# A change to a kernel

A Trainium2 kernel in Tile for eight cores. Each change is traced through the code before it is run; then its result is given, and at the end why.

## The inputs

From the reference program:

~~~python
D_MODEL = 1024
BATCH = 1
SEQ = 512
DEPTH = 2
CHUNK = 64
N_META = 16
WINDOW = 128
WINDOW_CHUNKS = WINDOW // CHUNK
HEAD_DIM = 64
ATTN_WIDTH = D_MODEL // 2
N_Q_HEADS = ATTN_WIDTH // HEAD_DIM
N_KV_HEADS = max(1, N_Q_HEADS // 4)
GQA_GROUP = N_Q_HEADS // N_KV_HEADS
KV_WIDTH = N_KV_HEADS * HEAD_DIM
ROPE_THETA = 10000.0
POOL_WIDTH = D_MODEL - ATTN_WIDTH
POOL_SIZES = (2, 4, 8, 16)
N_POOL_GROUPS = len(POOL_SIZES)
POOL_GROUP = POOL_WIDTH // N_POOL_GROUPS
IN_WIDTH = ATTN_WIDTH + 2 * KV_WIDTH + POOL_WIDTH
MIX_WIDTH = ATTN_WIDTH + POOL_WIDTH
D_FF = ((8 * D_MODEL // 3 + 127) // 128) * 128
CONV_WIDTH = 3
EPS = 1e-6
NEG_INF = -1e30
kernel_name = "hymba_swa_sink_pool_convffn"
_drawn_inputs = setup_float32
def setup_float32(seed: int = 0) -> dict:
    key = jax.random.key(0)
    ks = jax.random.split(key, 17)
    def nrm(k, shape, scale):
        return scale * jax.random.normal(k, shape, jnp.float32)
    return {
        "x": nrm(ks[0], (BATCH, SEQ, D_MODEL), 1.0),
        "meta_tokens": nrm(ks[1], (N_META, D_MODEL), 1.0),
        "attn_norm_g": 1.0 + nrm(ks[2], (DEPTH, D_MODEL), 0.02),
        "w_in": nrm(ks[3], (DEPTH, D_MODEL, IN_WIDTH), D_MODEL ** -0.5),
        "q_norm_g": 1.0 + nrm(ks[4], (DEPTH, HEAD_DIM), 0.02),
        "k_norm_g": 1.0 + nrm(ks[5], (DEPTH, HEAD_DIM), 0.02),
        "sinks": nrm(ks[6], (DEPTH, N_Q_HEADS), 0.5),
        "w_pool": nrm(ks[7], (DEPTH, N_POOL_GROUPS, POOL_GROUP, POOL_GROUP), POOL_GROUP ** -0.5),
        "pool_scale": 1.0 + nrm(ks[8], (DEPTH, POOL_WIDTH), 0.02),
        "w_out": nrm(ks[9], (DEPTH, MIX_WIDTH, D_MODEL), MIX_WIDTH ** -0.5),
        "ffn_norm_g": 1.0 + nrm(ks[10], (DEPTH, D_MODEL), 0.02),
        "w_gate": nrm(ks[11], (DEPTH, D_MODEL, D_FF), D_MODEL ** -0.5),
        "w_up": nrm(ks[12], (DEPTH, D_MODEL, D_FF), D_MODEL ** -0.5),
        "conv_w": nrm(ks[13], (DEPTH, CONV_WIDTH, D_FF), CONV_WIDTH ** -0.5),
        "conv_b": nrm(ks[14], (DEPTH, D_FF), 0.01),
        "w_down": nrm(ks[15], (DEPTH, D_FF, D_MODEL), D_FF ** -0.5),
    }
def setup_float32(seed=0):
    import zlib
    import numpy as np
    out = dict(_drawn_inputs(seed))
    spreads = {}
    factors = {'attn_norm_g': 3.397,
     'q_norm_g': 8.0,
     'k_norm_g': 8.0,
     'sinks': 8.0,
     'pool_scale': 3.806,
     'ffn_norm_g': 2.938,
     'conv_b': 8.0}
    for name, (base, spread) in spreads.items():
        noise = np.random.default_rng([zlib.crc32(name.encode()), seed]).standard_normal(out[name].shape)
        drawn = base * np.exp(spread * noise) if base else spread * noise
        out[name] = __import__('jax').numpy.asarray(drawn.astype(out[name].dtype))
    for name, factor in factors.items():
        out[name] = (out[name] * factor).astype(out[name].dtype)
    return out
def setup_inputs():
    return {k: jnp.asarray(v).astype(jnp.bfloat16) for k, v in setup_float32(0).items()}
~~~

## The kernel

This version passes the check below. Parts that the changes do not touch are left out, as marked.

~~~python
import numpy as np
import ml_dtypes
from concourse import mybir
import concourse.bass as bass
F32 = mybir.dt.float32
BF = mybir.dt.bfloat16
ACT = mybir.ActivationFunctionType
ALU = mybir.AluOpType
AX = mybir.AxisListType
G8 = [list(range(8))]
CORES = ("core_a", "core_b", "hbm")
DEPTH, D, T, OWN, META, HID = 2, 1024, 80, 64, 16, 352
# ... lines 13 to 21 left out
        "conv_w": (None, None, CORES),
        "conv_b": (None, CORES),
    }
def _tables():
    bf = ml_dtypes.bfloat16
    inv = 1.0 / (10000.0 ** (np.arange(0, 64, 2, dtype=np.float64) / 64))
# ... lines 28 to 35 stand in the diff
        sgn = np.where((np.arange(128) % 64) < 32, -1.0, 1.0)[:, None]
        rope[c, :, 0] = np.cos(ang)
        rope[c, :, 1] = np.sin(ang) * sgn
        for g, w in enumerate(POOLS):
            for t in range(T):
                p = pos[t]
                lo = max(0, p - w + 1)
                n = p - lo + 1
                for s in range(lo, p + 1):
                    if t >= 64:
                        amat[c, 64 + s, g, t] += 1.0 / n
                    elif s >= 16 + 64 * c:
                        amat[c, s - 16 - 64 * c, g, t] += 1.0 / n
# ... lines 49 to 53 left out
    perm = np.zeros((128, 128), np.float32)
    blk = np.zeros((128, 128), np.float32)
# ... lines 56 to 63 left out
    return sel.astype(bf), rope, amat.astype(bf), ahalo.astype(bf), mask.astype(bf), perm, blk.astype(bf), np.eye(128, dtype=np.float32)
def kernel(tc, ins, outs):
    nc = tc.nc
    out = outs[0]
    sel_t, rope_t, a_t, ah_t, mask_t, perm_t, blk_t, eye_t = [nc.inline_tensor(a, name=f"tab{i}") for i, a in enumerate(_tables())]
    eyeb_t = nc.inline_tensor(np.eye(128).astype(ml_dtypes.bfloat16), name="tabeyeb")
    import contextlib
    with contextlib.ExitStack() as es:
        cst = es.enter_context(tc.sbuf_pool(name="cst", bufs=1))
        wts = es.enter_context(tc.sbuf_pool(name="wts", bufs=1))
        wk = es.enter_context(tc.sbuf_pool(name="wk", bufs=2))
        wk1 = es.enter_context(tc.sbuf_pool(name="wk1", bufs=1))
        psp = es.enter_context(tc.psum_pool(name="psp", bufs=8))
        def ps(shape, dt=F32):
            n = 1
            for s in shape[1:]:
                n *= s
            full = psp.tile([128, 512], F32, name="ps")
            ap = full[:] if dt == F32 else full[:].bitcast(dt)
            ap = ap[0:shape[0], 0:n]
            if len(shape) == 3:
                ap = ap.rearrange("p (a b) -> p a b", b=shape[2])
            elif len(shape) == 4:
                ap = ap.rearrange("p (a b c) -> p a b c", b=shape[2], c=shape[3])
            return ap
        mm = nc.tensor.matmul
        V, S, P = nc.vector, nc.scalar, nc.gpsimd
# ... lines 91 to 93 left out
        def after(dma, gate):
            tc.add_manual_dep(dma.ins, gate.ins.name, SYNC, reason="load order")
        def bc(ap, shape):
            return ap.to_broadcast(shape)
        xt = cst.tile([T, D], BF, name="xt")
        eyeb = cst.tile([128, 128], BF, name="eyeb")
        stg = cst.tile([22, 128], BF, name="stg")
# ... lines 101 to 116 stand in the diff
                win=wts.tile([128, 8, 768], BF, name=f"win{l}"),
                wq=wts.tile([128, 8, 4, 2, 64], BF, name=f"wq{l}"),
                wout=wts.tile([128, 8, D], BF, name=f"wout{l}"),
                wpool=wts.tile([128, 4, 128], BF, name=f"wpool{l}"),
                wg=wts.tile([128, 8, HID], BF, name=f"wg{l}"),
                wu=wts.tile([128, 8, HID], BF, name=f"wu{l}"),
                wd=wts.tile([128, 3, D], BF, name=f"wd{l}"),
            ))
# ... lines 125 to 131 stand in the diff
        sel = cst.tile([8, 5, 128], BF, name="sel")
        def ld_kv(l, ks):
            src = ins["w_in"][l].rearrange("(k p) c -> p k c", p=128)
            return nc.sync.dma_start(out=W[l]["win"][:, ks, 0:256], in_=src[:, ks, 512:768])
        def ld_u(l, ks):
            src = ins["w_in"][l].rearrange("(k p) c -> p k c", p=128)
            return nc.sync.dma_start(out=W[l]["win"][:, ks, 256:768], in_=src[:, ks, 768:1280])
        QT = []
        def ld_q(l, ks):
            src = ins["w_in"][l].rearrange("(k p) c -> p k c", p=128)
# ... lines 142 to 145 left out
        def cp_q(l, half, eng):
            ks = slice(4 * half, 4 * half + 4)
            for a in range(2):
                dst = W[l]["wq"][:, ks, :, a, :]
                src = QT[2 * l + half][:, :, 256 * a:256 * a + 256].rearrange("p k (s d) -> p k s d", d=64)
                if eng is S:
                    S.activation(dst, src, ACT.Copy)
                else:
                    eng.tensor_copy(dst, src)
        def ld_wpool(l):
            return nc.sync.dma_start(out=W[l]["wpool"][:], in_=ins["w_pool"][l].rearrange("g c d -> c g d"))
        def ld_wout_hi(l):
            wo = ins["w_out"][l]
            return [nc.sync.dma_start(out=W[l]["wout"][:, k:k + 2, :], in_=wo[128 * k:128 * k + 256, :].rearrange("(k p) c -> p k c", p=128))
                    for k in (4, 6)]
        def ld_wout_lo(l):
            wo = ins["w_out"][l]
            return [nc.sync.dma_start(out=W[l]["wout"][64 * a:64 * a + 64, 0:4, :],
                                      in_=wo[256 * a:256 * a + 256, :].rearrange("(s d) c -> d s c", d=64)) for a in range(2)]
        def ld_gu(l):
            return [nc.sync.dma_start(out=W[l][n][:], in_=ins[s][l].rearrange("(k p) c -> p k c", p=128))
                    for n, s in (("wg", "w_gate"), ("wu", "w_up"))]
        def ld_d(l):
# ... lines 169 to 179 stand in the diff
        P.dma_start(out=sel[:], in_=sel_t[:, :, :])
        P.dma_start(out=mrow[:], in_=mask_t[bass.ds(pidP, 1)].rearrange("o p t -> (o p) t"))
        P.dma_start(out=amat[:], in_=a_t[bass.ds(pidP, 1)].rearrange("o p a t -> (o p) a t"))
        P.dma_start(out=ahal[:], in_=ah_t[bass.ds(pidP, 1)].rearrange("o p a t -> (o p) a t"))
        P.dma_start(out=stb[16:24, :], in_=ins["pool_scale"].rearrange("l (k p) -> (l k) p", p=128))
        P.dma_start(out=stb[0:16, :], in_=ins["ffn_norm_g"].rearrange("l (k p) -> (l k) p", p=128))
        for b in range(3):
            P.dma_start(out=stb[24 + 6 * b:30 + 6 * b, 0:HT[b]],
                        in_=ins["conv_w"].rearrange("l i h -> (l i) h")[:, 128 * b:128 * b + HT[b]])
            P.dma_start(out=stb[42 + 2 * b:44 + 2 * b, 0:HT[b]], in_=ins["conv_b"][:, 128 * b:128 * b + HT[b]])
        ld_u(0, K0)
        ld_u(0, K1)
        ld_wpool(0)
        ones = cst.tile([128, 128], BF, name="ones")
        V.memset(ones[:], 1.0)
        onesd = cst.tile([128, 128], BF, name="onesd")
        V.memset(onesd[:], 1.0 / 128)
        pm = cst.tile([128, T], BF, name="pm")
# ... lines 198 to 209 stand in the diff
            xp = ps([128, 4, T], BF)
            for k in range(4):
                kk = half * 4 + k
                nc.tensor.transpose(xp[:, k, :], xt[:, kk * 128:kk * 128 + 128], eyeb[0:T, 0:T])
            xps.append(xp)
        stp = ps([128, 22], BF)
        nc.tensor.transpose(stp, stg[:], eyeb[0:22, 0:22])
        vec = cst.tile([128, 22], F32, name="vec")
        V.tensor_copy(h[:, 0:4, :], xps[0])
        V.tensor_copy(vec[:], stp)
        S.activation(h[:, 4:8, :], xps[1], ACT.Copy)
        qg = cst.tile([128, 2], F32, name="qg")
        snt = cst.tile([8, 2], BF, name="snt")
        nsnk = cst.tile([128, 5, 2], F32, name="nsnk")
        vecb = cst.tile([128, 48], F32, name="vecb")
        def late_consts():
            V.tensor_scalar(qg[:], vec[:, 16:18], 0.125, None, op0=ALU.mult)
            V.tensor_copy(snt[:], vec[0:8, 20:22])
            snp = ps([128, 5, 2])
            for j in range(5):
                mm(snp[:, j, :], lhsT=sel[:, j, :], rhs=snt[:], start=True, stop=True)
            V.tensor_scalar(nsnk[:], snp, -1.0, None, op0=ALU.mult)
        def late_vecb():
# ... lines 233 to 243 stand in the diff
                V.tensor_tensor(lo[:, ks, :], hg[:, ks, :], hi[:, ks, :], ALU.subtract)
        def rms_tiles():
# ... lines 246 to 257 stand in the diff
            kp = ps([128, T])
            qp = ps([128, 4, T])
            ms = ps([128, T])
            mst = ps([T, 1])
            def kmm(src, k, first, end):
                mm(kp, lhsT=w["win"][:, k, 0:128], rhs=src[:, k, :], start=first, stop=end)
            def qmm(src, k, first, end):
# ... lines 265 to 294 stand in the diff
            mm(msk, lhsT=blk[:], rhs=sqk[:], start=True, stop=False)
            mm(msk, lhsT=onesd[:], rhs=et[:], start=False, stop=True)
            fk = wk1.tile([128, T], F32, name="fk")
            S.activation(fk[:], msk, ACT.Ln)
# ... lines 299 to 346 stand in the diff
                iv = cc.remote_dma_broadcast_einops(vall[:, 1:9, :], vs[0:64, :], remote_sem=cc.sems[0], repeat="R p f -> S p R f")
                iu = cc.remote_dma_broadcast_einops(uall[:, 1:9, :], us[48:64, :], remote_sem=cc.sems[1], repeat="R p f -> S p R f")
                cc.wait_inc(cc.sems[2], ik, acquire=[kall[:]])
                cc.wait_inc(cc.sems[0], iv, acquire=[vall[:]])
                cc.wait_inc(cc.sems[1], iu, acquire=[uall[:]])
            if l == 0:
                d = ld_wout_hi(0)
                after(d[0], kfi)
                d = ld_wout_lo(0)
                after(d[0], usi)
# ... lines 357 to 391 stand in the diff
            expj(1)
            S.activation(df[:], df[:], ACT.Exp)
# ... lines 394 to 412 stand in the diff
            pt2 = ps([64, 4, 128], BF)
            pts = wk1.tile([T, 5, 128], BF, name="pts")
            pts2 = wk1.tile([64, 4, 128], BF, name="pts2")
# ... lines 416 to 457 stand in the diff
            for hf in range(2):
                ks = slice(4 * hf, 4 * hf + 4)
                V.tensor_tensor(h2[:, ks, :], h[:, ks, :], ops[hf], ALU.add)
                S.activation(sq2[:, ks, :], h2[:, ks, :], ACT.Square)
                for k in range(4 * hf, 4 * hf + 4):
                    mm(ms2, lhsT=ones[:], rhs=sq2[:, k, :], start=(k == 0), stop=(k == 7))
            for hf in range(2):
                ks = slice(4 * hf, 4 * hf + 4)
# ... lines 466 to 471 stand in the diff
            S.preload_act_table_set("gelu_and_others")
            xh = [wk1.tile([128, 4, 64], BF, name=f"xh{i}") for i in range(2)]
            xm = wk1.tile([128, 8, META], BF, name="xm")
            xall = [wk1.tile([128, 8, 256], BF, name=f"xall{i}") for i in range(2)]
            for i in range(2):
                V.tensor_tensor(xh[i][:], hg2[:, 4 * i:4 * i + 4, 0:64], bc(r2[:, 0:64].unsqueeze(1), [128, 4, 64]), ALU.mult)
            xmi = V.tensor_tensor(xm[:], hg2[:, :, 64:80], bc(r2[:, 64:80].unsqueeze(1), [128, 8, META]), ALU.mult)
            with tc.collective(replica_groups=G8, shared_outs=[xall[0][:], xall[1][:]], sems=2) as cc:
                inc = [cc.remote_dma_broadcast_einops(xall[i][:], xh[i][:].rearrange("p k t -> p (k t)"), remote_sem=cc.sems[i],
                                                      repeat="R p f -> S p R f") for i in range(2)]
                for i in range(2):
                    cc.wait_inc(cc.sems[i], inc[i], acquire=[xall[i][:]])
            if not last:
# ... lines 485 to 490 stand in the diff
                n = HT[j % 3]
                cs = slice(128 * (j % 3), 128 * (j % 3) + n)
                xv = xall[i][:].rearrange("p r (k t) -> p k r t", k=4)
                r = None
                for k in range(4):
                    r = mm(gps[j][0:n, :], lhsT=wt[:, 4 * i + k, cs], rhs=xv[:, k], start=(i == 0 and k == 0), stop=(i == 1 and k == 3))
                return r
            cw = lambda j, i: vecb[0:HT[j], 24 + 6 * j + 3 * l + i:25 + 6 * j + 3 * l + i]
            cb = lambda j: vecb[0:HT[j], 42 + 2 * j + l:43 + 2 * j + l]
            mps = ps([128, 6, META])
            for j in range(3 if last else 6):
                wt = w["wg"] if j < 3 else w["wu"]
                n = HT[j % 3]
# ... lines 504 to 509 stand in the diff
            for j in (1, 2):
                n = HT[j]
                for i in range(3):
                    V.tensor_scalar(dg[0:n, j - 1, i, 0:n], eyeb[0:n, 0:n], cw(j, i), None, op0=ALU.mult)
            hid = wk1.tile([128, 3, 528], BF, name="hid")
            if not last:
                cm = wk1.tile([128, 3, META], F32, name="cm")
                gm = wk1.tile([128, 3, META], F32, name="gm")
                for j in range(3):
                    n = HT[j]
                    V.tensor_scalar(cm[0:n, j, :], gat[0:n, j, 0:16], cw(j, 0), cb(j), op0=ALU.mult, op1=ALU.add)
                    V.scalar_tensor_tensor(cm[0:n, j, :], gat[0:n, j, 1:17], cw(j, 1), cm[0:n, j, :], op0=ALU.mult, op1=ALU.add)
                    V.scalar_tensor_tensor(cm[0:n, j, :], gat[0:n, j, 2:18], cw(j, 2), cm[0:n, j, :], op0=ALU.mult, op1=ALU.add)
                S.activation(gm[:, 0:2, :], cm[:, 0:2, :], ACT.Gelu)
                S.activation(gm[0:96, 2, :], cm[0:96, 2, :], ACT.Gelu)
                V.tensor_tensor(hid[:, 0:2, 0:16], gm[:, 0:2, :], mps[:, 3:5, :], ALU.mult)
                V.tensor_tensor(hid[0:96, 2, 0:16], gm[0:96, 2, :], mps[0:96, 5, :], ALU.mult)
                cp_q(1, 0, V)
            for j in range(6):
                gi = gmm(j, 0)
                if j == 1 and not last:
                    ym = wk1.tile([128, 8, META], BF, name="ym")
                    ymr = wk1.tile([128, 8, 128], BF, name="ymr")
                    ymp = ps([128, 8, META])
                    for m in range(8):
                        for jj in range(3):
# ... lines 536 to 541 stand in the diff
            c1 = wk1.tile([128, 512], F32, name="c1")
            cps = [None, None, None]
            def evac(j):
                S.activation(gat[0:HT[j], j, 18:530], gps[j][0:HT[j], :], ACT.Copy)
            def gelu(j):
                n = HT[j]
                ge[j] = wk.tile([128, 512], BF, name="ge")
                src = c1[0:n, :] if j == 0 else cps[j][0:n, :]
                S.activation(ge[j][0:n, :], src, ACT.Gelu, bias=cb(j))
            def pconv(j):
                n = HT[j]
                cps[j] = ps([128, 512])
# ... lines 554 to 579 left out
            PC = ((0, 4), (4, 6), (6, 8))
            ys = [wk1.tile([128, 8, b - a, 64], BF, name=f"ys{i}") for i, (a, b) in enumerate(PC)]
            yr = [wk1.tile([128, 8, 64 * (b - a)], BF, name=f"yr{i}") for i, (a, b) in enumerate(PC)]
# ... lines 583 to 589 left out
            def yev(m):
                i = [q for q, (a, b) in enumerate(PC) if a <= m < b][0]
                dst = ys[i][:, :, m - PC[i][0], :]
                src = yps[m].rearrange("p (s t) -> p s t", t=64)
                if m % 2 == 0:
                    S.activation(dst, src, ACT.Copy)
                else:
                    V.tensor_copy(dst, src)
            for m in range(4):
                dmm(m, (0,))
            for m in range(4):
                dmm(m, (1,))
            for m in range(4):
                dmm(m, (2,))
                yev(m)
# ... lines 605 to 669 stand in the diff
                        cc.wait_inc(cc.sems[i], inc[i], acquire=[oall[i][:]])
                ov = out[0].rearrange("(r p) (i f) -> i p r f", p=64, i=4)
                for i in range(4):
                    nc.sync.dma_start(out=ov[i], in_=oall[i][:])
~~~

## The check

Each version is built for the chip and then run in the instruction-level simulator with its race detector on. The run must end, and the outputs must be finite and agree with the reference within bounds. A version can fail by a data race, a semaphore race, a deadlock, NaN or inf, wrong values, a read of memory that it has not written, or a refusal by the build. The simulator fills memory that was never written with NaN and refuses most reads of bytes that still belong to an earlier tile. Tile gives a tile its slot at its first write; tiles of one tag take their slots in the order in which the code first writes them, while other ready work may be reordered; a deadlock over slots is found when the kernel is built.

## Change 1, to the kernel above

~~~diff
--- before.py
+++ after.py
@@ -28,8 +28,8 @@
     rope = np.zeros((8, 128, 2, T), np.float32)
     amat = np.zeros((8, T, 4, T), np.float32)
     ahalo = np.zeros((8, 16, 4, T), np.float32)
-    mask = np.zeros((8, 1, 64), np.float32)
-    mask[0] = -1e30
+    mask = np.zeros((8, 1, 144), np.float32)
+    mask[0, :, 80:] = -1e30
     for c in range(8):
         pos = np.concatenate([16 + 64 * c + np.arange(64), np.arange(16)])
         ang = pos[None, :] * inv[np.arange(128) % 32][:, None]
@@ -101,16 +101,14 @@
         stb = cst.tile([48, 128], BF, name="stb")
         V.memset(stg[:], 0.0)
         V.memset(stb[:], 0.0)
-        pidV = nc.vector.partition_id()
-        pidP = nc.gpsimd.partition_id()
+        S.preload_act_table_set("natural_log_exp_and_others")
+        S.dma_start(out=xt[64:80, :], in_=ins["meta_tokens"][:, :])
         S.dma_start(out=eyeb[:], in_=eyeb_t[:, :])
-        S.dma_start(out=xt[64:80, :], in_=ins["meta_tokens"][:, :])
         S.dma_start(out=stg[0:16, :], in_=ins["attn_norm_g"].rearrange("l (k p) -> (l k) p", p=128))
         for c in range(2):
-            S.dma_start(out=stg[16:18, 64 * c:64 * c + 64], in_=ins["q_norm_g"][:, :])
-            S.dma_start(out=stg[18:20, 64 * c:64 * c + 64], in_=ins["k_norm_g"][:, :])
-        S.dma_start(out=stg[20:22, 0:8], in_=ins["sinks"][:, :])
-        S.preload_act_table_set("natural_log_exp_and_others")
+            P.dma_start(out=stg[16:18, 64 * c:64 * c + 64], in_=ins["q_norm_g"][:, :])
+            P.dma_start(out=stg[18:20, 64 * c:64 * c + 64], in_=ins["k_norm_g"][:, :])
+        P.dma_start(out=stg[20:22, 0:8], in_=ins["sinks"][:, :])
         W = []
         for l in range(DEPTH):
             W.append(dict(
@@ -125,7 +123,7 @@
         rope = cst.tile([128, 2, T], F32, name="rope")
         amat = cst.tile([T, 4, T], BF, name="amat")
         ahal = cst.tile([16, 4, T], BF, name="ahal")
-        mrow = cst.tile([1, 64], BF, name="mrow")
+        mrow = cst.tile([1, 144], BF, name="mrow")
         perm = cst.tile([128, 128], F32, name="perm")
         blk = cst.tile([128, 128], BF, name="blk")
         eye = cst.tile([128, 128], F32, name="eye")
@@ -169,11 +167,12 @@
             return [nc.sync.dma_start(out=W[l]["wd"][:, 0:2, :], in_=ins["w_down"][l, 0:256, :].rearrange("(k p) c -> p k c", p=128)),
                     nc.sync.dma_start(out=W[l]["wd"][0:96, 2, :], in_=ins["w_down"][l, 256:352, :])]
         K0, K1 = slice(0, 4), slice(4, 8)
+        S.dma_start(out=perm[:], in_=perm_t[:, :])
+        S.dma_start(out=blk[:], in_=blk_t[:, :])
+        pidP = nc.gpsimd.partition_id()
         nc.sync.dma_start(out=xt[0:64, :], in_=ins["x"][0])
         ld_kv(0, K0)
         ld_q(0, K0)
-        nc.sync.dma_start(out=perm[:], in_=perm_t[:, :])
-        nc.sync.dma_start(out=blk[:], in_=blk_t[:, :])
         ld_kv(0, K1)
         ld_q(0, K1)
         P.dma_start(out=rope[:], in_=rope_t[bass.ds(pidP, 1)].rearrange("o p a t -> (o p) a t"))
@@ -198,12 +197,20 @@
         V.memset(pm[:], 0.0)
         gat = cst.tile([128, 3, 530], BF, name="gat")
         V.memset(gat[:, :, 0:2], 0.0)
+        wz = cst.tile([128, 512], BF, name="wz")
+        V.memset(wz[:], 0.0)
+        pidV = nc.vector.partition_id()
         kall = cst.tile([128, 9, 64], F32, name="kall")
         vall = cst.tile([64, 9, 128], BF, name="vall")
         uall = cst.tile([16, 9, 512], BF, name="uall")
         V.memset(kall[:, 0, :], 0.0)
         V.memset(vall[:, 0, :], 0.0)
         V.memset(uall[:, 0, :], 0.0)
+        def spin(n):
+            wp = ps([128, 512])
+            for i in range(n):
+                mm(wp, lhsT=wz[:, 0:128], rhs=wz[:], start=(i == 0), stop=(i == n - 1))
+        spin(6)
         h = wk.tile([128, 8, T], F32, name="h")
         xps = []
         for half in range(2):
@@ -233,11 +240,10 @@
             sbp = ps([128, 48], BF)
             nc.tensor.transpose(sbp, stb[:], eyeb[0:48, 0:48])
             V.tensor_copy(vecb[:], sbp)
-        def norm_in(h, l, hf, hg, hi, lo, sq, part):
-            ks = slice(4 * hf, 4 * hf + 4)
+        def norm_in(h, l, a, b, hg, hi, lo, sq, part):
+            ks = slice(a, b)
             if part == 0:
-                V.tensor_tensor(hg[:, ks, :], h[:, ks, :],
-                                bc(vec[:, 8 * l + 4 * hf:8 * l + 4 * hf + 4].unsqueeze(2), [128, 4, T]), ALU.mult)
+                V.tensor_tensor(hg[:, ks, :], h[:, ks, :], bc(vec[:, 8 * l + a:8 * l + b].unsqueeze(2), [128, b - a, T]), ALU.mult)
                 S.activation(hi[:, ks, :], hg[:, ks, :], ACT.Copy)
                 S.activation(sq[:, ks, :], h[:, ks, :], ACT.Square)
             else:
@@ -246,12 +252,11 @@
             return (wk1.tile([128, 8, T], F32, name="hg"), wk1.tile([128, 8, T], BF, name="hi"),
                     wk1.tile([128, 8, T], BF, name="lo"), wk1.tile([128, 8, T], BF, name="sq"))
         hg, hi, lo, sq = rms_tiles()
-        norm_in(h, 0, 0, hg, hi, lo, sq, 0)
-        norm_in(h, 0, 1, hg, hi, lo, sq, 0)
-        norm_in(h, 0, 0, hg, hi, lo, sq, 1)
-        norm_in(h, 0, 1, hg, hi, lo, sq, 1)
+        norm_in(h, 0, 0, 4, hg, hi, lo, sq, 0)
+        norm_in(h, 0, 4, 8, hg, hi, lo, sq, 0)
+        norm_in(h, 0, 0, 4, hg, hi, lo, sq, 1)
+        norm_in(h, 0, 4, 8, hg, hi, lo, sq, 1)
         cp_q(0, 0, V)
-        cp_q(0, 1, V)
         for l in range(DEPTH):
             w = W[l]
             last = l == DEPTH - 1
@@ -265,30 +270,45 @@
                 for s in range(4):
                     mm(qp[:, s, :], lhsT=w["wq"][:, k, s].rearrange("p a d -> p (a d)"), rhs=src[:, k, :],
                        start=(first and s == 0), stop=end, skip_group_check=True)
+            vp = ps([T, 128])
+            up = ps([T, 512])
+            def vmm(k):
+                mm(vp, lhsT=hi[:, k, :], rhs=w["win"][:, k, 128:256], start=(k == 0), stop=(k == 7))
+            def umm(k):
+                mm(up, lhsT=hi[:, k, :], rhs=w["win"][:, k, 256:768], start=(k == 0), stop=(k == 7))
             for k in range(4):
                 kmm(hi, k, k == 0, False)
+            for k in range(4):
+                if l == 1:
+                    qmm(hi, k, k == 0, False)
             if l == 1:
                 for k in range(4):
+                    vmm(k)
+                for k in range(4):
+                    umm(k)
+            for k in range(4):
+                kmm(lo, k, False, False)
+            for k in range(4):
+                if l == 0:
                     qmm(hi, k, k == 0, False)
+                qmm(lo, k, False, False)
             for k in range(4, 8):
                 kmm(hi, k, False, False)
-            for k in range(8):
+            for k in range(4, 8):
                 kmm(lo, k, False, k == 7)
             for k in range(8):
                 mm(ms, lhsT=ones[:], rhs=sq[:, k, :], start=(k == 0), stop=(k == 7))
-            if l == 0:
-                for k in range(4):
-                    qmm(hi, k, k == 0, False)
+            for k in range(8):
+                mm(mst, lhsT=sq[:, k, :], rhs=ones[:, 0:1], start=(k == 0), stop=(k == 7))
             et = wk1.tile([128, T], BF, name="et")
             ks_ = wk1.tile([128, T], F32, name="ks")
             sqk = wk1.tile([128, T], BF, name="sqk")
             S.activation(ks_[:], kp, ACT.Copy, scale=vec[:, 18 + l:19 + l])
             S.activation(sqk[:], kp, ACT.Square)
             V.tensor_scalar(et[:], ms, EPS / D, EPS * EPS, op0=ALU.mult, op1=ALU.add)
-            for k in range(4, 8):
-                qmm(hi, k, False, False)
-            if l == 0:
-                late_consts()
+            if l == 1:
+                for k in range(4, 8):
+                    qmm(hi, k, False, False)
             rok = ps([128, T])
             mm(rok, lhsT=perm[:], rhs=ks_[:], start=True, stop=True)
             msk = ps([128, T])
@@ -299,48 +319,62 @@
             S.activation(fk[:], fk[:], ACT.Exp, scale=-0.5)
             t1k = wk1.tile([128, T], F32, name="t1k")
             t2k = wk1.tile([128, T], F32, name="t2k")
-            kf = wk1.tile([128, T], F32, name="kf")
+            kf = wk1.tile([128, 144], F32, name="kf")
             V.tensor_tensor(t1k[:], ks_[:], rope[:, 0, :], ALU.mult)
+            if l == 0:
+                cp_q(0, 1, V)
             V.tensor_tensor(t2k[:], rok, rope[:, 1, :], ALU.mult)
             V.tensor_tensor(t1k[:], t1k[:], t2k[:], ALU.add)
-            kfi = V.tensor_tensor(kf[:], t1k[:], fk[:], ALU.mult)
-            for k in range(8):
+            kfi = V.tensor_tensor(kf[:, 0:80], t1k[:], fk[:], ALU.mult)
+            for k in range(4, 8):
+                if l == 0:
+                    qmm(hi, k, False, False)
                 qmm(lo, k, False, k == 7)
-            for k in range(8):
-                mm(mst, lhsT=sq[:, k, :], rhs=ones[:, 0:1], start=(k == 0), stop=(k == 7))
+            if l == 0:
+                late_consts()
+            qs = wk1.tile([128, 4, T], F32, name="qs")
+            sqq = wk1.tile([128, 4, T], BF, name="sqq")
+            for c in (slice(0, 2), slice(2, 4)):
+                S.activation(qs[:, c, :], qp[:, c, :], ACT.Copy, scale=qg[:, l:l + 1])
+            S.activation(sqq[:], qp, ACT.Square)
+            if l == 1:
+                for k in range(4, 8):
+                    vmm(k)
+            roq = ps([128, 4, T])
+            mm(roq[:, 0:2, :], lhsT=perm[:], rhs=qs[:, 0:2, :], start=True, stop=True)
+            msq = ps([128, 4, T])
+            mm(roq[:, 2:4, :], lhsT=perm[:], rhs=qs[:, 2:4, :], start=True, stop=True)
+            mm(msq, lhsT=blk[:], rhs=sqq[:], start=True, stop=False)
+            mm(msq, lhsT=onesd[:], rhs=bc(et[:].unsqueeze(1), [128, 4, T]), start=False, stop=True)
             rt = wk1.tile([T, 1], F32, name="rt")
             S.activation(rt[:], mst, ACT.Ln, bias=EPS, scale=1.0 / D)
             S.activation(rt[:], rt[:], ACT.Exp, scale=-0.5)
-            vp = ps([T, 128])
-            for k in range(8):
-                mm(vp, lhsT=hi[:, k, :], rhs=w["win"][:, k, 128:256], start=(k == 0), stop=(k == 7))
-            qs = wk1.tile([128, 4, T], F32, name="qs")
-            sqq = wk1.tile([128, 4, T], BF, name="sqq")
-            S.activation(qs[:], qp, ACT.Copy, scale=qg[:, l:l + 1])
-            S.activation(sqq[:], qp, ACT.Square)
-            roq = ps([128, 4, T])
-            mm(roq, lhsT=perm[:], rhs=qs[:], start=True, stop=True)
-            msq = ps([128, 4, T])
-            mm(msq, lhsT=blk[:], rhs=sqq[:], start=True, stop=False)
-            mm(msq, lhsT=onesd[:], rhs=bc(et[:].unsqueeze(1), [128, 4, T]), start=False, stop=True)
-            vs = wk1.tile([T, 128], BF, name="vs")
-            us = wk1.tile([T, 512], BF, name="us")
-            V.tensor_scalar(vs[:], vp, rt[:], None, op0=ALU.mult)
             t1 = wk1.tile([128, 4, T], F32, name="t1")
             t2 = wk1.tile([128, 4, T], F32, name="t2")
             fq = wk1.tile([128, 4, T], F32, name="fq")
             S.activation(fq[:], msq, ACT.Ln)
             S.activation(fq[:], fq[:], ACT.Exp, scale=-0.5)
             V.tensor_tensor(t1[:], qs[:], bc(rope[:, 0:1, :], [128, 4, T]), ALU.mult)
-            V.tensor_tensor(t2[:], roq, bc(rope[:, 1:2, :], [128, 4, T]), ALU.mult)
-            V.tensor_tensor(t1[:], t1[:], t2[:], ALU.add)
+            for c in (slice(0, 2), slice(2, 4)):
+                V.tensor_tensor(t2[:, c, :], roq[:, c, :], bc(rope[:, 1:2, :], [128, 2, T]), ALU.mult)
+            for c in (slice(0, 2), slice(2, 4)):
+                V.tensor_tensor(t1[:, c, :], t1[:, c, :], t2[:, c, :], ALU.add)
+            vs = wk1.tile([T, 128], BF, name="vs")
+            us = wk1.tile([T, 512], BF, name="us")
             qf = wk1.tile([128, 4, 64], F32, name="qf")
             qm = wk1.tile([128, 4, META], F32, name="qm")
             V.tensor_tensor(qf[:], t1[:, :, 0:64], fq[:, :, 0:64], ALU.mult)
             V.tensor_tensor(qm[:], t1[:, :, 64:80], fq[:, :, 64:80], ALU.mult)
-            up = ps([T, 512])
-            for k in range(8):
-                mm(up, lhsT=hi[:, k, :], rhs=w["win"][:, k, 256:768], start=(k == 0), stop=(k == 7))
+            if l == 0:
+                for k in range(8):
+                    vmm(k)
+            sc = [ps([128, 2, 144]) for _ in range(2)]
+            for a in range(2):
+                for pr in range(2):
+                    mm(sc[a][:, pr, :], lhsT=ones[0:1, :], rhs=mrow[:], start=(pr == 0), stop=False, skip_group_check=True)
+            for k in range(8 if l == 0 else 4):
+                umm(k + (0 if l == 0 else 4))
+            V.tensor_scalar(vs[:], vp, rt[:], None, op0=ALU.mult)
             usi = S.activation(us[:], up, ACT.Copy, scale=rt[:])
             with tc.collective(replica_groups=G8, shared_outs=[kall[:], vall[:], uall[:]], sems=3) as cc:
                 ik = cc.remote_dma_broadcast_einops(kall[:, 1:9, :], kf[:, 0:64], remote_sem=cc.sems[2], repeat="R p f -> S p R f")
@@ -357,35 +391,34 @@
                 ld_gu(0)
                 nc.sync.dma_start(out=eye[:], in_=eye_t[:, :])
                 ld_d(0)
-            kpr = wk1.tile([128, 64], F32, name="kpr")
+            else:
+                d = ld_gu(1)
+                after(d[0], usi)
+                ld_d(1)
             vpr = wk1.tile([64, 128], BF, name="vpr")
             upr = wk1.tile([16, 512], BF, name="upr")
-            V.tensor_copy(kpr[:], kall[:, bass.ds(pidV, 1), :].squeeze(1))
+            V.tensor_copy(kf[:, 80:144], kall[:, bass.ds(pidV, 1), :].squeeze(1))
+            P.tensor_copy(vpr[:], vall[:, bass.ds(pidP, 1), :].squeeze(1))
+            P.tensor_copy(upr[:], uall[:, bass.ds(pidP, 1), :].squeeze(1))
             negm = wk1.tile([128, 5], F32, name="negm")
-            sc = [ps([128, 2, 144]) for _ in range(2)]
             sm = ps([128, 16])
             for a in range(2):
                 A = slice(64 * a, 64 * a + 64)
                 for pr in range(2):
-                    mm(sc[a][:, pr, 0:80], lhsT=qf[A, 2 * pr:2 * pr + 2, :].rearrange("p s t -> p (s t)"), rhs=kf[A, :], start=True, stop=True)
+                    mm(sc[a][:, pr, :], lhsT=qf[A, 2 * pr:2 * pr + 2, :].rearrange("p s t -> p (s t)"), rhs=kf[A, :],
+                       start=False, stop=True, skip_group_check=True)
             for a in range(2):
                 A = slice(64 * a, 64 * a + 64)
                 mm(sm[A, :], lhsT=qm[A].rearrange("p s t -> p (s t)"), rhs=kf[A, 64:80], start=True, stop=True)
-            for a in range(2):
-                A = slice(64 * a, 64 * a + 64)
-                for pr in range(2):
-                    mm(sc[a][:, pr, 80:144], lhsT=qf[A, 2 * pr:2 * pr + 2, :].rearrange("p s t -> p (s t)"), rhs=kpr[A, :], start=True, stop=False)
-                    mm(sc[a][:, pr, 80:144], lhsT=ones[0:1, :], rhs=mrow[:], start=False, stop=True)
-            V.tensor_reduce(negm[:, 4:5], sm, AX.X, ALU.max, negate=True)
             nsk = nsnk[:, :, l]
             df = wk1.tile([128, 5], F32, name="df")
-            for a in range(2):
-                V.tensor_reduce(negm[:, 2 * a:2 * a + 2], sc[a], AX.X, ALU.max, negate=True)
-                cs = slice(0, 2) if a == 0 else slice(2, 5)
-                V.tensor_tensor(negm[:, cs], negm[:, cs], nsk[:, cs], ALU.min)
-            V.tensor_tensor(df[:], negm[:], nsk, ALU.subtract)
             pj = wk1.tile([128, 4, 144], BF, name="pj")
             den = wk1.tile([128, 5], F32, name="den")
+            GR = (slice(0, 2), slice(2, 4), slice(4, 5))
+            for a in range(3):
+                V.tensor_reduce(negm[:, GR[a]], sc[a] if a < 2 else sm, AX.X, ALU.max, negate=True)
+                V.tensor_tensor(negm[:, GR[a]], negm[:, GR[a]], nsk[:, GR[a]], ALU.min)
+            V.tensor_tensor(df[:], negm[:], nsk, ALU.subtract)
             def expj(j):
                 S.activation(pj[:, j, :], sc[j // 2][:, j % 2, :], ACT.Exp, bias=negm[:, j:j + 1], accum_out=den[:, j:j + 1])
             expj(0)
@@ -394,19 +427,19 @@
             expj(2)
             expj(3)
             S.activation(pm[:, 64:80], sm, ACT.Exp, bias=negm[:, 4:5], accum_out=den[:, 4:5])
-            V.tensor_copy(vpr[:], vall[:, bass.ds(pidV, 1), :].squeeze(1))
-            V.tensor_copy(upr[:], uall[:, bass.ds(pidV, 1), :].squeeze(1))
             if l == 0:
                 late_vecb()
             pp = ps([128, 4, T])
             for g in range(4):
-                mm(pp[:, g, :], lhsT=us[:, 128 * g:128 * g + 128], rhs=amat[:, g, :], start=True, stop=False)
-                mm(pp[:, g, :], lhsT=upr[:, 128 * g:128 * g + 128], rhs=ahal[:, g, :], start=False, stop=True)
+                mm(pp[:, g, :], lhsT=us[:, 128 * g:128 * g + 128], rhs=amat[:, g, :], start=(g == 0), stop=False, skip_group_check=True)
+            for g in range(4):
+                mm(pp[:, g, :], lhsT=upr[:, 128 * g:128 * g + 128], rhs=ahal[:, g, :], start=False, stop=True, skip_group_check=True)
             pds = wk1.tile([128, 4, T], BF, name="pds")
             V.tensor_copy(pds[:], pp)
             yp = ps([128, 4, T])
             for g in range(4):
                 mm(yp[:, g, :], lhsT=w["wpool"][:, g, :], rhs=pds[:, g, :], start=True, stop=True)
+            spin(2)
             mix = wk1.tile([128, 8, T], BF, name="mix")
             rcp = wk1.tile([128, 5], F32, name="rcp")
             pt = ps([T, 5, 128], BF)
@@ -416,42 +449,46 @@
             pmn = wk1.tile([128, T], BF, name="pmn")
             op = ps([128, 4, T])
             ops = [ps([128, 4, T]), ps([128, 4, T])]
+            def outp(hf, ks):
+                for k in ks:
+                    for m in range(4 * hf, 4 * hf + 4):
+                        mm(ops[hf][:, m % 4, :], lhsT=w["wout"][:, k, 128 * m:128 * m + 128], rhs=mix[:, k, :],
+                           start=(k == 4 and m % 4 == 0), stop=(k == 3), skip_group_check=True)
+            def pv(a):
+                A = slice(64 * a, 64 * a + 64)
+                mm(op[A, :, 0:64], lhsT=vs[:, A], rhs=pts[:, 2 * a:2 * a + 2, :], start=True, stop=False)
+                mm(op[A, :, 0:64], lhsT=vpr[:, A], rhs=pts2[:, 2 * a:2 * a + 2, :], start=False, stop=True)
             for a in range(2):
-                cs = slice(0, 2) if a == 0 else slice(2, 5)
+                cs = GR[a]
                 V.tensor_tensor(den[:, cs], den[:, cs], df[:, cs], ALU.add)
                 V.reciprocal(rcp[:, cs], den[:, cs])
                 for j in (2 * a, 2 * a + 1):
                     V.tensor_scalar(pj[:, j, :], pj[:, j, :], rcp[:, j:j + 1], None, op0=ALU.mult)
                     nc.tensor.transpose(pt[:, j, :], pj[:, j, 0:80], eyeb[:])
                     nc.tensor.transpose(pt2[:, j, :], pj[:, j, 80:144], eyeb[:])
+                if a == 1:
+                    V.tensor_tensor(den[:, 4:5], den[:, 4:5], df[:, 4:5], ALU.add)
+                    V.reciprocal(rcp[:, 4:5], den[:, 4:5])
+                    V.tensor_scalar(pmn[:], pm[:], rcp[:, 4:5], None, op0=ALU.mult)
+                    nc.tensor.transpose(pt[:, 4, :], pmn[:], eyeb[:])
+                V.tensor_copy(pts[:, 2 * a:2 * a + 2, :], pt[:, 2 * a:2 * a + 2, :])
+                S.activation(pts2[:, 2 * a:2 * a + 2, :], pt2[:, 2 * a:2 * a + 2, :], ACT.Copy)
                 if a == 0:
                     V.tensor_tensor(mix[:, 4:8, :], yp, bc(vecb[:, 16 + 4 * l:20 + 4 * l].unsqueeze(2), [128, 4, T]), ALU.mult)
-                    V.tensor_copy(pts[:, 0:2, :], pt[:, 0:2, :])
-                    S.activation(pts2[:, 0:2, :], pt2[:, 0:2, :], ACT.Copy)
-                    for k in (4, 5, 6, 7):
-                        for m in range(8):
-                            mm(ops[m // 4][:, m % 4, :], lhsT=w["wout"][:, k, 128 * m:128 * m + 128], rhs=mix[:, k, :],
-                               start=(k == 4 and m % 4 == 0), stop=False, skip_group_check=True)
+                    outp(0, (4, 5, 6, 7))
+                    pv(0)
                 else:
-                    V.tensor_scalar(pmn[:], pm[:], rcp[:, 4:5], None, op0=ALU.mult)
-                    nc.tensor.transpose(pt[:, 4, :], pmn[:], eyeb[:])
-                    V.tensor_copy(pts[:, 2:5, :], pt[:, 2:5, :])
-                    S.activation(pts2[:, 2:4, :], pt2[:, 2:4, :], ACT.Copy)
-            for a in range(2):
-                A = slice(64 * a, 64 * a + 64)
-                mm(op[A, :, 0:64], lhsT=vs[:, A], rhs=pts[:, 2 * a:2 * a + 2, :], start=True, stop=False)
-                mm(op[A, :, 0:64], lhsT=vpr[:, A], rhs=pts2[:, 2 * a:2 * a + 2, :], start=False, stop=True)
-                mm(op[A, :, 64:80], lhsT=vs[:, A], rhs=pts[:, 4, A], start=True, stop=True)
-                if a == 0:
-                    S.activation(mix[A, 0:4, :], op[A], ACT.Copy)
-                else:
-                    V.tensor_copy(mix[A, 0:4, :], op[A])
+                    S.activation(pts[:, 4, :], pt[:, 4, :], ACT.Copy)
+                    pv(1)
+                    for c in range(2):
+                        A = slice(64 * c, 64 * c + 64)
+                        mm(op[A, :, 64:80], lhsT=vs[:, A], rhs=pts[:, 4, A], start=True, stop=True)
+                    V.tensor_copy(mix[0:64, 0:4, :], op[0:64])
+                    S.activation(mix[64:128, 0:4, :], op[64:128], ACT.Copy)
+                    outp(1, (4, 5, 6, 7))
             h2 = wk1.tile([128, 8, T], F32, name="h2")
             for hf in range(2):
-                for k in range(4):
-                    for m in range(4 * hf, 4 * hf + 4):
-                        mm(ops[m // 4][:, m % 4, :], lhsT=w["wout"][:, k, 128 * m:128 * m + 128], rhs=mix[:, k, :],
-                           start=False, stop=(k == 3), skip_group_check=True)
+                outp(hf, (0, 1, 2, 3))
             sq2 = wk1.tile([128, 8, T], BF, name="sq2", tag="sq")
             hg2 = wk1.tile([128, 8, T], F32, name="hg2", tag="hg")
             ms2 = ps([128, T])
@@ -466,6 +503,7 @@
                 V.tensor_tensor(hg2[:, ks, :], h2[:, ks, :],
                                 bc(vecb[:, 8 * l + 4 * hf:8 * l + 4 * hf + 4].unsqueeze(2), [128, 4, T]), ALU.mult)
             h = h2
+            spin(4)
             r2 = wk1.tile([128, T], F32, name="r2")
             S.activation(r2[:], ms2, ACT.Ln, bias=EPS, scale=1.0 / D)
             S.activation(r2[:], r2[:], ACT.Exp, scale=-0.5)
@@ -485,6 +523,13 @@
                 d = ld_q(1, K0)
                 after(d, xmi)
                 ld_q(1, K1)
+                ld_kv(1, K0)
+                ld_kv(1, K1)
+                ld_u(1, K0)
+                ld_u(1, K1)
+                ld_wpool(1)
+                ld_wout_hi(1)
+                ld_wout_lo(1)
             gps = [ps([128, 512]) for _ in range(6)]
             def gmm(j, i):
                 wt = w["wg"] if j < 3 else w["wu"]
@@ -504,6 +549,13 @@
                 cs = slice(128 * (j % 3), 128 * (j % 3) + n)
                 for k in range(8):
                     mm(mps[0:n, j, :], lhsT=wt[:, k, cs], rhs=xm[:, k, :], start=(k == 0), stop=(k == 7))
+            if last:
+                hT = wts.tile([64, 8, 128], F32, name="hT", tag="wq0")
+                for hf in range(2):
+                    htp = ps([64, 4, 128])
+                    for m in range(4):
+                        mm(htp[:, m, :], lhsT=h[:, 4 * hf + m, 0:64], rhs=eye[:], start=True, stop=True)
+                    S.activation(hT[:, 4 * hf:4 * hf + 4, :], htp, ACT.Copy)
             S.activation(gat[:, 0:2, 2:18], mps[:, 0:2, :], ACT.Copy)
             S.activation(gat[0:96, 2, 2:18], mps[0:96, 2, :], ACT.Copy)
             dg = wk1.tile([128, 2, 3, 128], BF, name="dg")
@@ -536,6 +588,9 @@
                             n = HT[jj]
                             mm(ymp[:, m, :], lhsT=w["wd"][0:n, jj, 128 * m:128 * m + 128], rhs=hid[0:n, jj, 0:16], start=(jj == 0), stop=(jj == 2))
                     S.activation(ym[:], ymp, ACT.Copy)
+                    with tc.collective(replica_groups=G8, shared_outs=[ymr[:]], sems=1) as cc:
+                        im = cc.remote_dma_broadcast_einops(ymr[:], ym[:].rearrange("p m t -> p (m t)"), remote_sem=cc.sems[0], repeat="R p f -> S p R f")
+                        cc.wait_inc(cc.sems[0], im, acquire=[ymr[:]])
             for j in range(3):
                 gmm(j, 1)
             ge = [None] * 3
@@ -605,65 +660,46 @@
             for m in range(4, 8):
                 dmm(m, (0, 1, 2))
                 yev(m)
-            so = [y[:] for y in yr] + ([] if last else [ymr[:]])
+                if m == 6 and not last:
+                    h3 = wk.tile([128, 8, T], F32, name="h")
+                    smm = ps([128, 8, META])
+                    for r in range(8):
+                        mm(smm, lhsT=eyeb[:], rhs=ymr[:, r, :].rearrange("p (m t) -> p m t", t=META), start=(r == 0), stop=(r == 7))
+                    V.tensor_tensor(h3[:, :, 64:80], h[:, :, 64:80], smm, ALU.add)
+            spin(3)
+            so = [y[:] for y in yr]
             with tc.collective(replica_groups=G8, shared_outs=so, sems=len(so)) as cc:
                 inc = []
-                if not last:
-                    im = cc.remote_dma_broadcast_einops(ymr[:], ym[:].rearrange("p m t -> p (m t)"), remote_sem=cc.sems[3], repeat="R p f -> S p R f")
                 for i in range(3):
                     inc.append(cc.remote_dma_broadcast_einops(yr[i][:], ys[i][:].rearrange("p s m t -> p s (m t)"), remote_sem=cc.sems[i],
                                                               rearrange="R p S f -> S p R f"))
-                if not last:
-                    cc.wait_inc(cc.sems[3], im, acquire=[ymr[:]])
                 for i in range(3):
                     cc.wait_inc(cc.sems[i], inc[i], acquire=[yr[i][:]])
             if not last:
-                d = ld_kv(1, K0)
-                after(d, gi)
-                ld_kv(1, K1)
-                ld_u(1, K0)
-                ld_u(1, K1)
-                ld_wpool(1)
-                ld_wout_hi(1)
-                ld_wout_lo(1)
-                h3 = wk.tile([128, 8, T], F32, name="h")
-                smm = ps([128, 8, META])
-                for r in range(8):
-                    mm(smm, lhsT=eyeb[:], rhs=ymr[:, r, :].rearrange("p (m t) -> p m t", t=META), start=(r == 0), stop=(r == 7))
-                V.tensor_tensor(h3[:, :, 64:80], h[:, :, 64:80], smm, ALU.add)
                 hg, hi, lo, sq = rms_tiles()
                 for i in range(3):
                     a, b = PC[i]
                     sump = ps([128, b - a, 64])
                     for r in range(8):
                         mm(sump, lhsT=eyeb[:], rhs=yr[i][:, r, :].rearrange("p (m t) -> p m t", t=64), start=(r == 0), stop=(r == 7))
-                    hi3 = V.tensor_tensor(h3[:, a:b, 0:64], h[:, a:b, 0:64], sump, ALU.add)
-                    if i == 0:
-                        norm_in(h3, 1, 0, hg, hi, lo, sq, 0)
-                        norm_in(h3, 1, 0, hg, hi, lo, sq, 1)
-                d = ld_gu(1)
-                after(d[0], hi3)
-                ld_d(1)
+                    V.tensor_tensor(h3[:, a:b, 0:64], h[:, a:b, 0:64], sump, ALU.add)
+                    norm_in(h3, 1, a, b, hg, hi, lo, sq, 0)
+                    if i:
+                        norm_in(h3, 1, PC[i - 1][0], PC[i - 1][1], hg, hi, lo, sq, 1)
+                norm_in(h3, 1, 6, 8, hg, hi, lo, sq, 1)
                 h = h3
-                norm_in(h, 1, 1, hg, hi, lo, sq, 0)
-                norm_in(h, 1, 1, hg, hi, lo, sq, 1)
             else:
                 fin = [wk1.tile([64, 256], BF, name=f"fin{i}") for i in range(4)]
                 oall = [wk1.tile([64, 8, 256], BF, name=f"oall{i}", tag=t) for i, t in enumerate(("xall0", "xall1", "ys0", "hg"))]
                 fo = [ps([64, 4, 128]) for _ in range(2)]
-                for m in range(8):
-                    mm(fo[m // 4][:, m % 4, :], lhsT=h[:, m, 0:64], rhs=eye[:], start=(m % 4 == 0), stop=False, skip_group_check=True)
                 for i in range(3):
                     for m in range(*PC[i]):
                         c = 64 * (m - PC[i][0])
                         for r in range(8):
-                            mm(fo[m // 4][:, m % 4, :], lhsT=yr[i][:, r, c:c + 64], rhs=eyeb[:], start=False, stop=(r == 7), skip_group_check=True)
+                            mm(fo[m // 4][:, m % 4, :], lhsT=yr[i][:, r, c:c + 64], rhs=eyeb[:], start=(r == 0), stop=(r == 7))
                         if m % 2:
-                            dst, src = fin[m // 2][:], fo[m // 4][:, m % 4 - 1:m % 4 + 1, :].rearrange("p a b -> p (a b)")
-                            if m % 4 == 1:
-                                V.tensor_copy(dst, src)
-                            else:
-                                S.activation(dst, src, ACT.Copy)
+                            V.tensor_tensor(fin[m // 2][:].rearrange("p (a b) -> p a b", b=128), fo[m // 4][:, m % 4 - 1:m % 4 + 1, :],
+                                            hT[:, m - 1:m + 1, :], ALU.add)
                 with tc.collective(replica_groups=G8, shared_outs=[o[:] for o in oall], sems=4) as cc:
                     inc = [cc.remote_dma_broadcast_einops(oall[i][:], fin[i][:], remote_sem=cc.sems[i], repeat="R p f -> S p R f") for i in range(4)]
                     for i in range(4):
~~~

### Trace

1. Hunks in order.
 - The mask table and `mrow` grow from 64 to 144 columns, with -1e30 in columns 80 on.
 - Small loads move between the ACT, SP and Pool queues. `pidP` and `pidV` are made later.
 - `wz` and `spin` add matmuls into `ps` tiles that nothing reads.
 - `norm_in` takes a range `a, b`.
 - The projection matmuls into `kp, qp, vp, up, ms, mst` are reordered, differently for l=0 and l=1.
 - `kf` grows to 144 columns and `kpr` goes. `sc` starts with mask matmuls. Pool makes the `vpr`, `upr` copies.
 - Softmax, `pp`, `pts`, `op` and `ops` are regrouped.
 - Layer 1 weight loads move earlier, except `ld_gu(1)` and `ld_d(1)`, which move later. `ymr` gets its own collective inside the gate loop, and `smm` moves to `m == 6`.
 - `hT`, tag "wq0", replaces the `h` matmuls into `fo`.

2. Names and first writes. `pidP` stands before `P.dma_start(out=rope[:]...`, its first printed use. `pidV` stands before the `kall` copy. Among the removed names are `kpr`, `hi3` and the old `cs` of the softmax; no printed line still reads them. `gi` is assigned and no longer used. All printed `norm_in` calls pass seven tensors and ranges in the new order. `stg` rows 16 to 21 come from Pool DMAs after `V.memset(stg[:], 0.0)`, and the transpose of `stg` reads them; Tile orders these by tile access.

3. `kp` accumulation. The order is hi 0..3 with start at k=0, lo 0..3, hi 4..7, lo 4..7 with stop at 7. That is one start, and all sixteen terms.
 For `qp` at l=0: `qmm(hi, 0, True, ..)` starts at s=0 only; for s=1..3 the bits are clear after that start, so those columns overwrite. `qmm(lo, 0)` follows and adds. Then k=1..3 run, and later hi and lo for 4..7. At l=1: hi 0..3, lo 0..3, hi 4..7, lo 4..7. Each layer has 16 terms per s, with the start first.

4. Is `wq` half 1 written before it is read at l=0? `cp_q(0, 1, V)` stands after `t1k` and before `for k in range(4, 8): if l == 0: qmm(hi, ...)`. Earlier `qmm` calls use k<4, which is half 0. Order holds. `qg` comes from `late_consts()`, which precedes `qs`.

5. `vp` and `up` at l=1: `vmm(0..3)`, `umm(0..3)` early, `vmm(4..7)` after `sqq`, and `umm(k + 4)` for four trips. At l=0 both run 0..7. Start is k=0 and stop is k=7 in each. They are separate `ps` tiles, hence separate banks, so an open group in one is not cleared by a start in another.

6. `sc` with `start=False` on QK. For `sc[a]`, pr=0 starts, clearing the whole bank's bits and writing columns 0..143. Does pr=1 without start add to stale data? Its columns' bits were just cleared and only 0..143 set, so 144..287 overwrite. QK then adds on both halves. The PSUM page of the Trainium skill gives exactly this add-or-overwrite rule, and no other start touches those two banks between. Core 0: -1e30 plus a finite score stays about -1e30; other cores add zero. Columns 80..143 are the previous chunk, matching `kf[:, 80:144]`.

7. Row tiles on `sc[1]`: the mask uses row 0 and QK uses rows 64..127, in one bank. Can both be in flight? Between them stand `umm` matmuls over all 128 rows, and QK must wait for the `kf[:, 80:144]` copy, which waits on the `kall` collective fed by `kf`. At l=0, could that copy already be done when the mask issues? The queue still places `umm` and, for a=1, the `sc[0]` QK pair between. MATMULs start and complete in program order per the tensor engine page, so `umm` stays between them unless the scheduler moves the mask late, but that order alone does not keep row tiles apart; a possible adjacency rests on reordering not shown. No failure is established.

8. `kf` bytes: 0..79 by `kfi`, 80..143 by the V copy, before QK reads all 144. The remote send reads only 0..63. `vpr` and `upr` are copied on Pool from SBUF to SBUF, with a Pool register; GpSimd touches no PSUM there. Both follow the `acquire` waits.

9. Softmax groups. `sc[a]` reduces to [128,2] in `GR[a]`, `sm` to [128,1] in 4:5. All five `negm` columns are written before `df`. `den[:, 4:5]` is added to `df` in the a=1 branch only, once.

10. `pp`: g=0 starts, g=1..3 overwrite on cleared bits, then the four `ahal` terms add. `roq` in two halves: the second start clears bits of a finished half and leaves its data. The `t2` reads and the second matmul share a bank, and Tile serializes that pair.

11. `op`. `pv(0)` starts and adds on partitions 0..63, `pv(1)` on 64..127; different quadrants, so the starts do not cross. The columns 64:80 matmuls start after both are complete. `mix` then reads all 80 columns. `outp`: `ops[0]` starts at k=4, m=0; `ops[1]` at k=4, m=4; k=0..3 follow for both. `pts[:, 4, :]` is written by ACT before its use.

12. PSUM slots, eight of one tag. l=1 first writes: `kp, qp, vp, up, ms, mst, rok, msk`. That is eight; then `roq` needs one. `kp` frees with `ks_` and `sqk`, `ms` with `et`, neither depending on `roq`. `sc` then joins `vp, up, mst, roq, msq`: seven.
 Around attention, `yp, pt, pt2, ops0, op, ops1` plus `ms2` make seven, with `sc`, `sm` and `pp` freed by earlier reads. `spin` tiles need only their own matmuls. At the last layer, `htp` twice comes after `mps` and before any `gps`; ACT frees each. `smm` comes between `yps[6]` and `yps[7]`, freed by the `h3` add, which needs `h` and `ymr`. No cycle appears.

13. `ymr`: `ym` is written, then sent, with `cc.wait_inc(cc.sems[0], im, acquire=[ymr[:]])`; `smm` reads later. The y collective now has sems 0..2 for three sends, `sems=len(so)`=3. Every core sends `ym` before any wait for `smm`, so no cross-core circle.

14. `hT` under tag "wq0": 8·128·4 = 4096 bytes against `wq0`'s 8·4·2·64·2 = 8192. Does anyone read `wq0` in layer 1? `w["wq"]` is `W[1]` there. The `htp` product is `h` transposed through the fp32 `eye`, with separate columns. `fin` adds `fo` (the one PSUM input) to `hT` slices m-1..m, both on partitions 0..63. Each `fo` group starts after the previous one in its bank stopped.

15. Layer 1 `norm_in`: ranges (0,4), (4,6), (6,8); part 1 runs for i-1 and finally for 6..8. All eight `lo` slices are made. h3 columns 64:80 come from `smm`, before `norm_in`.

16. The weight loads for layer 1 that move earlier go to `win1`, `wout1`, `wpool1`, tiles no layer 0 line reads; `ld_gu(1)` and `ld_d(1)` precede that layer's FFN.
 Space: `wz` 1024, `mrow` +160, `kf` +256, `kpr` -256 bytes. The `QT` allocation is left out, so the total cannot be formed.

17. No printed line leads to a failure. The riskiest new access is QK adding onto the early mask in `sc`; it closes with `start=(pr == 0)` on the mask and `start=False` on QK. Left uncertain are the SBUF total and slot order through unseen lines. The forecast is a pass.

Verdict before the run: it passes the check (chance of passing: 86 in 100).

### Result

The version passed the check.

## Why change 1 passed

A near version read memory that it had not written, or went out of bounds:

~~~text
concourse.bass_interp.WorkerFailure: Worker process crashed during simulation: 1 (exit code 1), 2 (exit code 1), 3 (exit code 1), 4 (exit code 1), 5 (exit code 1), 6 (exit code 1), 7 (exit code 1), 8 (exit code 1)
Worker 1 raised RuntimeError: Attempt to read data for sbuf tensor wq0_127 (id: 11) accessed memory that's uninitialized
(The other workers' errors are in this exception's `raised`, and on stderr.)
~~~

From that version to this one:

~~~diff
--- before.py
+++ after.py
@@ -307,6 +307,7 @@
             S.activation(sqk[:], kp, ACT.Square)
             V.tensor_scalar(et[:], ms, EPS / D, EPS * EPS, op0=ALU.mult, op1=ALU.add)
-            for k in range(4, 8):
-                qmm(hi, k, False, False)
+            if l == 1:
+                for k in range(4, 8):
+                    qmm(hi, k, False, False)
             rok = ps([128, T])
             mm(rok, lhsT=perm[:], rhs=ks_[:], start=True, stop=True)
@@ -327,4 +328,6 @@
             kfi = V.tensor_tensor(kf[:, 0:80], t1k[:], fk[:], ALU.mult)
             for k in range(4, 8):
+                if l == 0:
+                    qmm(hi, k, False, False)
                 qmm(lo, k, False, k == 7)
             if l == 0:
~~~

The place that the near version broke is the second half of `wq0` in layer 0. The passing kernel called `cp_q(0, 1, V)` before the `for l in range(DEPTH)` loop, so every `qmm` came after it. The change moves that copy down, after the `t1k` product, under `if l == 0:`.

In the near version `for k in range(4, 8): qmm(hi, k, False, False)` still ran for both layers, before that copy. In layer 0 it read `w["wq"][:, k, s]` for k=4..7 before anything wrote those columns. The message names `wq0_127` and "uninitialized", which fits; the near version had no other unwritten part of that tile at that point.

The passing version puts that loop under `if l == 1:`, where `wq1` is the tile, and adds the layer 0 `qmm(hi, ...)` to the later loop, after the copy. The earlier layer 0 calls use k=0..3, which `cp_q(0, 0, V)` wrote before the loop.

That the simulator refuses a read of bytes never written comes from the check as stated and the message. Tile takes its dependencies from the accesses already issued to a tile, so it orders a read only behind writes that stand earlier in the code. The accumulation still holds, with one start at k=0, s=0 and sixteen terms per column group.

The trace in hindsight. The forecast was right. Step 4 decided it: "Earlier `qmm` calls use k<4, which is half 0", and the layer 0 calls with k=4..7 stand after `cp_q(0, 1, V)`. Recounted: sixteen terms in step 3, the slot counts in step 12, 4096 and 8192 bytes in step 14, and the byte changes in step 16. Steps 12 and 16 leaned on left-out lines, and step 7 left a reordering open. The pass settles for this build that the slots suffice and the space fits, and that the simulator reported nothing on the `sc` banks; it settles nothing about row tiles on a chip.

To carry over. When a copy that fills half of a tile is moved later, list every read of that half by loop index and by layer, and check that each one stands after the copy in the code.
